# A change to a kernel

A Trainium2 kernel in Tile for eight cores. Each change is traced through the code before it is run; then its result is given, and at the end why.

## The inputs

From the reference program:

~~~python
D_MODEL = 1024
BATCH = 1
SEQ = 512
DEPTH = 1
N_Q_HEADS = 8
N_KV_HEADS = 2
HEAD_DIM = 64
ATTN_WIDTH = N_Q_HEADS * HEAD_DIM
WINDOW = 128
BLOCK = 128
CONV_WIDTH = D_MODEL - ATTN_WIDTH
CONV_K = 3
QKV_COLS = (N_Q_HEADS + 2 * N_KV_HEADS) * HEAD_DIM
IN_COLS = QKV_COLS + 3 * CONV_WIDTH
N_EXPERTS = 32
TOP_K = 4
D_FF = D_MODEL
SWIGLU_ALPHA = 1.702
SWIGLU_LIMIT = 7.0
MOE_BLOCK = 128
EPS = 1e-5
kernel_name = "hymba_conv_swa_sink_alibi_moe"
_drawn_inputs = setup_float32
def setup_float32(seed: int = 0) -> dict:
    key = jax.random.key(0)
    ks = jax.random.split(key, 16)
    f32 = jnp.float32
    nrm = lambda k, shape, scale: jax.random.normal(k, shape, f32) * scale
    return {
        'x': nrm(ks[0], (BATCH, SEQ, D_MODEL), 1.0),
        'g_mix': 1.0 + nrm(ks[1], (DEPTH, D_MODEL), 0.02),
        'w_in': nrm(ks[2], (DEPTH, D_MODEL, IN_COLS), D_MODEL ** -0.5),
        'conv_w': nrm(ks[3], (DEPTH, CONV_K, CONV_WIDTH), CONV_K ** -0.5),
        'sinks': nrm(ks[4], (DEPTH, N_Q_HEADS), 0.5),
        'g_attn_out': 1.0 + nrm(ks[5], (DEPTH, ATTN_WIDTH), 0.02),
        'g_conv_out': 1.0 + nrm(ks[6], (DEPTH, CONV_WIDTH), 0.02),
        'w_out': nrm(ks[7], (DEPTH, D_MODEL, D_MODEL), D_MODEL ** -0.5),
        'g_ffn': 1.0 + nrm(ks[8], (DEPTH, D_MODEL), 0.02),
        'w_router': nrm(ks[9], (DEPTH, D_MODEL, N_EXPERTS), D_MODEL ** -0.5),
        'b_router': nrm(ks[10], (DEPTH, N_EXPERTS), 0.01),
        'w1': nrm(ks[11], (DEPTH, N_EXPERTS, D_MODEL, 2 * D_FF), D_MODEL ** -0.5),
        'b1': nrm(ks[12], (DEPTH, N_EXPERTS, 2 * D_FF), 0.02),
        'w2': nrm(ks[13], (DEPTH, N_EXPERTS, D_FF, D_MODEL), D_FF ** -0.5),
        'b2': nrm(ks[14], (DEPTH, N_EXPERTS, D_MODEL), 0.02),
        'g_final': 1.0 + nrm(ks[15], (D_MODEL,), 0.02),
    }
def setup_float32(seed=0):
    import zlib
    import numpy as np
    out = dict(_drawn_inputs(seed))
    spreads = {}
    factors = {'b1': 6.77, 'b2': 7.859, 'g_final': 2.865}
    for name, (base, spread) in spreads.items():
        noise = np.random.default_rng([zlib.crc32(name.encode()), seed]).standard_normal(out[name].shape)
        drawn = base * np.exp(spread * noise) if base else spread * noise
        out[name] = __import__('jax').numpy.asarray(drawn.astype(out[name].dtype))
    for name, factor in factors.items():
        out[name] = (out[name] * factor).astype(out[name].dtype)
    return out
def setup_inputs():
    return {k: jnp.asarray(v).astype(jnp.bfloat16) for k, v in setup_float32(0).items()}
~~~

## The kernel

This version passes the check below.

~~~python
import math
import numpy as np
import ml_dtypes
import concourse.bass as bass
from concourse import mybir
from concourse import libnrt
AF = mybir.ActivationFunctionType
ALU = mybir.AluOpType
BF = mybir.dt.bfloat16
F32 = mybir.dt.float32
F16 = mybir.dt.float16
EPS = 1e-5
C = 96
ALL = [list(range(8))]
def input_shard_spec():
    ax = ("core_a", "core_b", "hbm")
    return {
        "sinks": (None, ax),
        "conv_w": (None, None, ax),
        "g_attn_out": (None, ax),
        "g_conv_out": (None, ax),
        "w1": (None, ax, None, None),
        "b1": (None, ax, None),
        "w2": (None, ax, None, None),
    }
def _slopes():
    t = np.zeros((8, 128), np.float32)
    for h in range(8):
        t[h] = -8.0 * 2.0 ** (-(h + 1.0))
    return t.reshape(1024, 1)
def kernel(tc, ins, outs):
    nc = tc.nc
    x, w_in, w_out = ins["x"], ins["w_in"], ins["w_out"]
    w1, w2 = ins["w1"], ins["w2"]
    stab = nc.inline_tensor(_slopes(), "stab")
    SYNC = mybir.DependencyInfo(mybir.DependencyClass.Sync, mybir.DependencyReason.DATA)
    with (
        tc.sbuf_pool(name="k", bufs=1) as pool,
        tc.sbuf_pool(name="w", bufs=10) as wpool,
        tc.sbuf_pool(name="d", bufs=2) as dp,
        tc.psum_pool(name="ps", bufs=1) as psp,
    ):
        def T(name, shape, dt=BF, p=pool, tag=None):
            return p.tile(list(shape), dt, name=name, tag=tag or name)
        cnt = [0]
        def P(tag, shape, dt=F32):
            cnt[0] += 1
            return psp.tile(list(shape), dt, name=f"p{cnt[0]}", tag=f"b{tag}")
        mix = T("mix", [128, 8, 128])
        mx = T("mx", [128, 8, 128])
        h_own = T("h_own", [128, 512])
        hall = T("hall", [128, 4, 1024])
        M = T("M", [64, 32])
        G = T("G", [64, 32])
        mkp = T("mkp", [128, 7, 4])
        Gm = T("Gm", [128, 4, 4])
        rs = T("rs", [128, 4, 1024])
        fo = T("fo", [128, 512])
        fin = hall[:].rearrange("p a (b f) -> p (a b) f", b=2)
        with tc.collective(
            replica_groups=ALL,
            shared_outs=[mx[:], hall[:], mkp[:], Gm[:], rs[:]],
            sems=10,
        ) as cc, tc.manual_schedule():
            xs = T("xs", [128, 4, 1024], BF, tag="xs")
            vt = T("vt", [32, 128])
            nc.vector.memset(vt[:], 0.0)
            vt2 = T("vt2", [72, 128])
            small = [
                (vt[0:8, :], ins["g_mix"][0].rearrange("(k p) -> k p", p=128)),
                (vt[8:11, 64:128], ins["conv_w"][0]),
                (vt[11:12, 0:64], ins["g_attn_out"][:, :]),
                (vt[11:12, 64:128], ins["g_conv_out"][:, :]),
            ]
            for t in range(4):
                nc.sync.dma_start(out=xs[:, t, :], in_=x[0, t * 128:(t + 1) * 128, :])
                if t == 1:
                    sp = nc.sync.partition_id()
                    q64 = sp * 64
                    kvo = (sp >> 2) * 64
                if t >= 1:
                    nc.sync.dma_start(out=small[t - 1][0], in_=small[t - 1][1])
            nc.sync.dma_start(out=small[3][0], in_=small[3][1])
            wi = T("wi", [128, 3, 8, 128])
            wv = w_in[0].rearrange("(k p) c -> p k c", p=128)
            slope = T("slope", [128, 1], F32)
            snk_b = T("snk_b", [128, 1])
            for g, (o0, o1) in enumerate(((q64, 1280 + q64), (512 + kvo, 1792 + q64), (640 + kvo, 768 + q64))):
                nc.sync.dma_start(out=wi[:, g, :, 0:64], in_=wv[:, :, bass.ds(o0, 64)])
                nc.sync.dma_start(out=wi[:, g, :, 64:128], in_=wv[:, :, bass.ds(o1, 64)])
                if g == 0:
                    nc.sync.dma_start(out=slope[:], in_=stab[bass.ds(sp * 128, 128), :])
                    nc.sync.dma_start(out=snk_b[:], in_=ins["sinks"][0:1, :].to_broadcast([128, 1]))
            nc.sync.dma_start(out=vt2[0:8, :], in_=ins["g_ffn"][0].rearrange("(k p) -> k p", p=128))
            nc.sync.dma_start(out=vt2[8:72, :], in_=ins["b1"][0].rearrange("e (j p) -> (e j) p", p=128))
            wo = T("wo", [128, 8, 1024], BF, tag="big")
            for cc0 in (0, 4):
                for hh in range(2):
                    r0 = hh * 512 + cc0 * 64
                    nc.sync.dma_start(
                        out=wo[hh * 64:hh * 64 + 64, cc0:cc0 + 4],
                        in_=w_out[0, r0:r0 + 256, :].rearrange("(c p) f -> p c f", p=64),
                    )
            xo = T("xo", [128, 512])
            gfb = T("gfb", [128, 512])
            gfin = T("gfin", [128, 512])
            wr = T("wr", [128, 8, 32])
            nc.sync.dma_start(out=wr[:], in_=ins["w_router"][0].rearrange("(k p) e -> p k e", p=128))
            for hh in range(2):
                cs = slice(hh * 512, hh * 512 + 512)
                rsl = slice(hh * 64, hh * 64 + 64)
                nc.sync.dma_start(out=xo[rsl, :], in_=x[0, bass.ds(q64, 64), cs])
                nc.sync.dma_start(out=gfb[rsl, :], in_=ins["g_ffn"][0:1, cs].to_broadcast([64, 512]))
            brb = T("brb", [64, 32])
            nc.sync.dma_start(out=brb[:], in_=ins["b_router"][0:1, :].to_broadcast([64, 32]))
            b2 = T("b2", [32, 1024])
            ahead = [4]
            wdma, todo, W1, W2 = [], [], {}, {}
            def plan():
                for e in range(4):
                    for ci in range(4):
                        W1[e, ci] = w = wpool.tile([128, 8, 2, 256], BF, name=f"w1_{e}_{ci}", tag="w")
                        for g in range(2):
                            c0 = g * 1024 + ci * 256
                            for kh in range(2):
                                yield (w[:, 4 * kh:4 * kh + 4, g, :],
                                       w1[0, e, kh * 512:kh * 512 + 512, c0:c0 + 256].rearrange("(k p) f -> p k f", p=128))
                    for n in range(2):
                        W2[e, n] = w = wpool.tile([128, 8, 512], BF, name=f"w2_{e}_{n}", tag="w")
                        if e == 3 and n == 1:
                            for ch in range(2):
                                for kh in range(2):
                                    c0 = ch * 256
                                    yield (w[:, 4 * kh:4 * kh + 4, c0:c0 + 256],
                                           w2[0, e, kh * 512:kh * 512 + 512, 512 + c0:768 + c0].rearrange("(k p) f -> p k f", p=128))
                        else:
                            for g in range(4):
                                yield (w[:, 2 * g:2 * g + 2, :],
                                       w2[0, e, g * 256:g * 256 + 256, n * 512:n * 512 + 512].rearrange("(k p) f -> p k f", p=128))
            pieces_left = plan()
            def push(n, after=None):
                for _ in range(n):
                    nxt = next(pieces_left, None)
                    if nxt is None:
                        return
                    i = nc.sync.dma_start(out=nxt[0], in_=nxt[1])
                    if len(wdma) >= ahead[0]:
                        tc.add_manual_dep(i.ins, wdma[-ahead[0]].ins.name, SYNC, reason="pace")
                    if after is not None:
                        tc.add_manual_dep(i.ins, after.ins.name, SYNC, reason="turn")
                        after = None
                    wdma.append(i)
            tiny = T("tiny", [128, 1], F32)
            mhalf = T("mhalf", [128, 2], F32)
            nc.gpsimd.memset(mhalf[:], -0.5)
            nc.scalar.activation(tiny[:], mhalf[:, 0:1], AF.Exp)
            warm = T("warm", [128, 512])
            nc.gpsimd.memset(warm[:], 0.0)
            dif = T("dif", [128, 128], F32)
            nc.gpsimd.iota(dif[:], pattern=[[-1, 128]], base=0, channel_multiplier=1, allow_small_or_imprecise_dtypes=True)
            idb = T("ident", [128, 128])
            idf = T("idf", [128, 128], F32)
            idh = T("idh", [128, 128], F16)
            nc.vector.tensor_scalar(out=idh[:], in0=dif[:], scalar1=0.0, scalar2=None, op0=ALU.is_equal)
            nc.vector.tensor_scalar(out=idb[:], in0=dif[:], scalar1=0.0, scalar2=None, op0=ALU.is_equal)
            ident = idb
            idb = idb[:]
            nc.vector.tensor_scalar(out=idf[:], in0=dif[:], scalar1=0.0, scalar2=None, op0=ALU.is_equal)
            upp_t = T("upp", [128, 128])
            nc.vector.tensor_scalar(out=upp_t[:], in0=dif[:], scalar1=0.0, scalar2=None, op0=ALU.is_le)
            upp = upp_t[:]
            pairf = T("pairf", [128, 128], F32)
            for o in (0, 64):
                nc.vector.tensor_tensor(out=pairf[:, o:o + 64], in0=idf[:, 0:64], in1=idf[:, 64:128], op=ALU.add)
            s16 = T("s16", [128, 16], F32)
            nc.vector.tensor_reduce(out=s16[:], in_=idf[:].rearrange("p (r q) -> p q r", q=16), axis=mybir.AxisListType.X, op=ALU.add)
            dist = T("dist", [128, 256], F32)
            nc.gpsimd.iota(dist[:], pattern=[[-1, 256]], base=128, channel_multiplier=1, allow_small_or_imprecise_dtypes=True)
            bia = T("bia", [128, 256], F32)
            pen = T("pen", [128, 256], F32)
            nc.vector.tensor_scalar(out=pen[:], in0=dist[:], scalar1=0.0, scalar2=-1e30, op0=ALU.is_lt, op1=ALU.mult)
            nc.vector.tensor_scalar(out=bia[:], in0=dist[:], scalar1=128.0, scalar2=-1e30, op0=ALU.is_ge, op1=ALU.mult)
            nc.vector.tensor_tensor(out=pen[:], in0=pen[:], in1=bia[:], op=ALU.add)
            iot = T("iot", [128, C])
            nc.gpsimd.iota(iot[:], pattern=[[1, C]], base=1, channel_multiplier=0, allow_small_or_imprecise_dtypes=True)
            iota = iot[:]
            upad = T("upad", [128, 514])
            nc.gpsimd.memset(upad[64:128, 0:2], 0.0)
            def late_consts():
                nc.gpsimd.memset(ones[:], 1.0)
                nc.gpsimd.memset(mkp[:, 0:3, :], 0.0)
                nc.gpsimd.memset(msk2[:], 0.0)
                nc.gpsimd.memset(msk2[0:64, 0:1], 1.0)
                nc.gpsimd.memset(msk2[64:128, 1:2], 1.0)
                nc.gpsimd.memset(selt[:], 0.0)
                nc.gpsimd.memset(s3[:], 0.0)
                for a in range(4):
                    nc.gpsimd.tensor_copy(out=selt[:, a, 16 * a:16 * a + 16], in_=s16[:])
            ones = T("ones", [128, 128])
            msk2 = T("msk2", [128, 2])
            mask2 = msk2[:]
            selt = T("selt", [128, 4, 64])
            sel = selt[:]
            s3 = T("s3", [128, 2], F32)
            def heat(n, bank=7):
                pw = P(bank, [128, 512])
                for _ in range(n):
                    nc.tensor.matmul(pw[:], lhsT=warm[:, 0:128], rhs=warm[:], start=True, stop=True)
            heat(6)
            vec1 = T("vec1", [128, 32], F32)
            vec = T("vec", [128, 72], F32)
            vecb = T("vecb", [128, 8])
            b1p = T("b1p", [128, 64], F32)
            snk = T("snk", [128, 1], F32)
            dg = T("dg", [128, 3, 64])
            def pow_half(name, m, n, width=1):
                r = T(name + "r", [n, width], F32)
                nc.gpsimd.tensor_tensor(out=r[:], in0=m, in1=mhalf[0:n, 0:width], op=ALU.pow)
                return r
            qkv = T("qkv", [128, 3, 512], F16)
            vn = T("vn", [128, 4, 64], F16)
            sb = T("sb", [128, 4, 257], F32)
            ssq = T("ssq", [128, 4], F32)
            junk = T("junk", [128, 1024])
            xT = T("xT", [128, 8, 512], F16, tag="xT")
            xn, rx = {}, {}
            junkv = T("junkv", [128, 1024])
            def norm_sq(t):
                if t == 1:
                    nc.vector.tensor_tensor_reduce(
                        out=junkv[:], in0=xs[:, t, :], in1=xs[:, t, :], scale=1.0, scalar=0.0,
                        op0=ALU.mult, op1=ALU.add, accum_out=ssq[:, t:t + 1])
                else:
                    nc.scalar.activation(junk[:], xs[:, t, :], AF.Square, accum_out=ssq[:, t:t + 1])
                m = T(f"m{t}", [128, 1], F32)
                nc.gpsimd.tensor_scalar(out=m[:], in0=ssq[:, t:t + 1], scalar1=1.0 / 1024, scalar2=EPS, op0=ALU.mult, op1=ALU.add)
                rx[t] = pow_half(f"r{t}", m[:], 128)
            def norm_x(t):
                xn[t] = T("xn", [128, 1024], F16, dp)
                nc.vector.tensor_scalar(out=xn[t][:], in0=xs[:, t, :], scalar1=rx[t][:, 0:1], scalar2=None, op0=ALU.mult)
            def norm_b(t):
                for half in range(2):
                    pt = P((2 * t + half) % 4, [128, 4, 128], F16)
                    for k in range(4):
                        kk = half * 4 + k
                        nc.tensor.transpose(pt[:, k, :], xn[t][:, kk * 128:(kk + 1) * 128], idh[:])
                    dst = xT[:, half * 4:half * 4 + 4, t * 128:(t + 1) * 128]
                    if half == 0:
                        nc.scalar.activation(dst, pt[:], AF.Copy)
                    else:
                        nc.vector.tensor_copy(out=dst, in_=pt[:])
            def fold(g, eng):
                eng.tensor_tensor(out=wi[:, g].bitcast(F16), in0=wi[:, g], in1=vecb[:].unsqueeze(2).to_broadcast([128, 8, 128]), op=ALU.mult)
            def gemm(g, th):
                for k in range(8):
                    nc.tensor.matmul(pg3[g][:, th * 256:th * 256 + 256], lhsT=wi[:, g, k, :].bitcast(F16), rhs=xT[:, k, th * 256:th * 256 + 256], start=(k == 0), stop=(k == 7))
            norm_sq(0)
            norm_sq(1)
            norm_sq(2)
            pv = P(6, [128, 32], BF)
            nc.tensor.transpose(pv[:], vt[:], idb[0:32, 0:32])
            nc.vector.tensor_copy(out=vec1[:], in_=pv[:])
            nc.vector.tensor_copy(out=vecb[:], in_=vec1[:, 0:8])
            heat(2)
            norm_x(0)
            norm_x(1)
            norm_b(0)
            heat(1)
            norm_sq(3)
            norm_x(2)
            norm_b(1)
            heat(1)
            fold(0, nc.vector)
            norm_x(3)
            norm_b(2)
            norm_b(3)
            fold(1, nc.gpsimd)
            fold(2, nc.vector)
            nc.vector.tensor_copy(out=snk[:], in_=snk_b[:])
            nc.vector.scalar_tensor_tensor(out=bia[:], in0=dist[:], scalar=slope[:, 0:1], in1=pen[:], op0=ALU.mult, op1=ALU.add)
            for k in range(3):
                nc.gpsimd.tensor_scalar(out=dg[64:128, k, :], in0=ident[64:128, 64:128], scalar1=vec1[64:128, 8 + k:9 + k], scalar2=None, op0=ALU.mult)
            nc.gpsimd.tensor_copy(out=sb[:, :, 256:257], in_=snk[:].unsqueeze(1).to_broadcast([128, 4, 1]))
            pg3 = [P(4 + g, [128, 512]) for g in range(3)]
            gemm(0, 0)
            gemm(0, 1)
            nc.scalar.activation(qkv[:, 0, :], pg3[0][:], AF.Copy)
            gemm(1, 0)
            gemm(1, 1)
            nc.vector.tensor_copy(out=qkv[:, 1, :], in_=pg3[1][:])
            gemm(2, 0)
            hi = slice(64, 128)
            pss = [P(0, [128, 2, 256]), P(1, [128, 2, 256])]
            for n in range(4):
                s0, s1 = n * 128, n * 128 + 128
                j0 = 128 if n == 0 else 0
                k0 = s0 if n == 0 else s0 - 128
                nc.tensor.matmul(pss[n // 2][:, n % 2, j0:256], lhsT=qkv[0:64, 0, s0:s1], rhs=qkv[0:64, 1, k0:s1], start=True, stop=True)
            gemm(2, 1)
            nc.gpsimd.tensor_tensor(out=upad[hi, 2:514], in0=qkv[hi, 0, :], in1=qkv[hi, 1, :], op=ALU.mult)
            pes, dens, pTs, pns = {}, {}, {}, {}
            def soft_a(n):
                j0 = 128 if n == 0 else 0
                ps = pss[n // 2][:, n % 2]
                mm = T(f"mm{n}", [128, 1], F32)
                nc.vector.tensor_tensor_reduce(
                    out=sb[:, n, j0:256], in0=ps[:, j0:256], in1=bia[:, j0:256], scale=0.125, scalar=snk[:, 0:1],
                    op0=ALU.add, op1=ALU.max, accum_out=mm[:])
                nm = T(f"nm{n}", [128, 1], F32)
                nc.vector.tensor_scalar(out=nm[:], in0=mm[:], scalar1=-1.0, scalar2=None, op0=ALU.mult)
                pes[n] = T(f"pe{n}", [128, 257], F16)
                dens[n] = T(f"den{n}", [128, 1], F32)
                nc.scalar.activation(pes[n][:, j0:257], sb[:, n, j0:257], AF.Exp, bias=nm[:, 0:1], accum_out=dens[n][:])
            def soft_b(n):
                j0 = 128 if n == 0 else 0
                rden = T(f"rden{n}", [128, 1], F32)
                nc.vector.reciprocal(out=rden[:], in_=dens[n][:])
                pns[n] = T("pn", [128, 256], F16, dp)
                nc.vector.tensor_scalar(out=pns[n][:, j0:256], in0=pes[n][:, j0:256], scalar1=rden[:, 0:1], scalar2=None, op0=ALU.mult)
            def soft_c(n):
                j0 = 128 if n == 0 else 0
                pp = P((3, 7, 5, 0)[n], [128, 256], F16)
                for j in ([1] if n == 0 else [0, 1]):
                    nc.tensor.transpose(pp[:, j * 128:j * 128 + 128], pns[n][:, j * 128:j * 128 + 128], idh[:])
                pTs[n] = T(f"pT{n}", [128, 256], F16)
                if n == 3:
                    nc.vector.tensor_copy(out=pTs[n][:, j0:256], in_=pp[:, j0:256])
                else:
                    nc.scalar.activation(pTs[n][:, j0:256], pp[:, j0:256], AF.Copy)
            soft_a(0)
            soft_a(1)
            nc.scalar.activation(qkv[:, 2, :], pg3[2][:], AF.Copy)
            soft_b(0)
            soft_a(2)
            po = P(2, [128, 4, 64], F16)
            for n in range(4):
                nc.tensor.transpose(po[:, n, :], qkv[0:64, 2, n * 128:n * 128 + 128], idh[0:64, 0:64])
            nc.scalar.activation(vn[:], po[:], AF.Copy)
            py = P(4, [128, 512])
            for k in range(3):
                nc.tensor.matmul(py[hi, :], lhsT=dg[hi, k, :], rhs=upad[hi, k:k + 512], start=(k == 0), stop=(k == 2))
            soft_b(1)
            soft_a(3)
            soft_c(0)
            soft_c(1)
            soft_b(2)
            cm = T("cm", [128, 512], F32)
            cmv = cm[hi, :].rearrange("p (s t) -> p s t", s=8)
            nc.vector.tensor_tensor(out=cm[hi, :], in0=py[hi, :], in1=qkv[hi, 2, :], op=ALU.mult)
            nc.gpsimd.tensor_scalar(out=mix[hi, :, 0:64], in0=cmv, scalar1=vec1[hi, 11:12], scalar2=None, op0=ALU.mult)
            soft_b(3)
            soft_c(2)
            soft_c(3)
            pq = P(1, [64, 512])
            for n in range(4):
                js = [1] if n == 0 else [0, 1]
                for j in js:
                    nc.tensor.matmul(pq[:, n * 128:n * 128 + 128], lhsT=vn[:, n - 1 + j, :], rhs=pTs[n][:, j * 128:j * 128 + 128], start=(j == js[0]), stop=(j == 1))
            pqv = pq[:].rearrange("p (s t) -> p s t", s=8)
            nc.scalar.activation(mix[hi, :, 64:128], cmv, AF.Square)
            nc.scalar.activation(mix[0:64, :, 64:128], pqv, AF.Square)
            nc.vector.tensor_scalar(out=mix[0:64, :, 0:64].bitcast(F16), in0=pqv, scalar1=vec1[0:64, 11:12], scalar2=None, op0=ALU.mult)
            push(14)
            i = cc.remote_dma_broadcast_einops(mx[:], mix[:], remote_sem=cc.sems[0], rearrange="R p S t -> S p R t")
            push(14)
            cc.wait_inc(cc.sems[0], i, acquire=[mx[:]])
            pv2 = P(6, [128, 72], BF)
            nc.tensor.transpose(pv2[:], vt2[:], idb[0:72, 0:72])
            nc.vector.tensor_copy(out=vec[:], in_=pv2[:])
            heat(10)
            late_consts()
            nc.gpsimd.tensor_scalar(out=b1p[:], in0=vec[:, 8:72], scalar1=1.0, scalar2=None, op0=ALU.add)
            pA = P(2, [128, 512])
            pC = P(3, [128, 512])
            psq = P(4, [128, 2])
            for hh in range(2):
                for c_ in range(8):
                    nc.tensor.matmul(psq[64 * hh:64 * hh + 64, :], lhsT=mx[:, c_, 64:128], rhs=mask2, start=(c_ == 0), stop=(c_ == 7))
            for c in range(8):
                for rr, pp in ((0, pA), (1, pC)):
                    for hh in range(2):
                        lh = mx[64 * rr:64 * rr + 64, c, 0:64]
                        nc.tensor.matmul(
                            pp[64 * hh:64 * hh + 64, :], lhsT=lh if rr else lh.bitcast(F16),
                            rhs=wo[64 * rr:64 * rr + 64, c, 512 * hh:512 * hh + 512], start=(c == 0), stop=(c == 7))
            sq2 = T("sq2", [128, 2], F32)
            nc.vector.tensor_scalar(out=sq2[:], in0=psq[:], scalar1=1.0 / 512, scalar2=EPS, op0=ALU.mult, op1=ALU.add)
            wrf = T("wrf", [128, 8, 32], F32)
            nc.vector.tensor_tensor(
                out=wrf[:], in0=wr[:], in1=vec[:, 0:8].unsqueeze(2).to_broadcast([128, 8, 32]), op=ALU.mult)
            rac = pow_half("rac", sq2[:], 128, 2)
            x1 = T("x1", [128, 512], F32)
            xc = T("xc", [128, 512], F32)
            nc.scalar.activation(xc[:], pC[:], AF.Copy, scale=rac[:, 1:2])
            nc.vector.scalar_tensor_tensor(out=x1[:], in0=pA[:], scalar=rac[:, 0:1], in1=xo[:], op0=ALU.mult, op1=ALU.add)
            nc.vector.tensor_tensor(out=x1[:], in0=x1[:], in1=xc[:], op=ALU.add)
            s2 = T("s2", [128, 1], F32)
            nc.scalar.activation(junk[:, 0:512], x1[:], AF.Square, accum_out=s2[:])
            px = P(5, [128, 4, 128])
            for j in range(4):
                nc.tensor.transpose(px[:, j, :], x1[:, j * 128:j * 128 + 128], idf[:])
            pz = P(6, [128, 1])
            nc.tensor.matmul(pz[:], lhsT=pairf[:], rhs=s2[:], start=True, stop=True)
            m2 = T("m2", [128, 1], F32)
            nc.vector.tensor_scalar(out=m2[:], in0=pz[:], scalar1=1.0 / 1024, scalar2=EPS, op0=ALU.mult, op1=ALU.add)
            r2 = pow_half("r2_", m2[:], 128)
            x1T = T("x1T", [128, 4, 128], F32)
            nc.scalar.activation(x1T[:], px[:], AF.Copy)
            nc.vector.scalar_tensor_tensor(out=h_own[:], in0=x1[:], scalar=r2[:, 0:1], in1=gfb[:], op0=ALU.mult, op1=ALU.mult)
            def send_h(hh):
                i = cc.remote_dma_broadcast_einops(
                    hall[:, :, 512 * hh:512 * hh + 512], h_own[64 * hh:64 * hh + 64, :], remote_sem=cc.sems[1 + hh],
                    repeat="R (a q) f -> S (R q) a f", sizes={"a": 4, "q": 16})
                cc.wait_inc(cc.sems[1 + hh], i, acquire=[hall[:, :, 512 * hh:512 * hh + 512]])
            send_h(0)
            pl = P(6, [64, 32])
            for j in range(8):
                hh, jj = divmod(j, 4)
                nc.tensor.matmul(pl[:], lhsT=x1T[:, jj, 64 * hh:64 * hh + 64], rhs=wrf[:, j, :], start=(j == 0), stop=(j == 7))
            lg = T("lg", [64, 32], F32)
            nc.vector.scalar_tensor_tensor(out=lg[:], in0=pl[:], scalar=r2[0:64, 0:1], in1=brb[:], op0=ALU.mult, op1=ALU.add)
            m8 = T("m8", [64, 8], F32)
            nc.vector.max(out=m8[:], in_=lg[:])
            nc.vector.tensor_scalar(out=M[:], in0=lg[:], scalar1=m8[:, 3:4], scalar2=None, op0=ALU.is_ge)
            i = cc.remote_dma_broadcast_einops(
                mkp[:, 3:7, :], M[:], remote_sem=cc.sems[3], rearrange="R (a q) (S e) -> S (R q) a e", sizes={"a": 4, "q": 16})
            cc.wait_inc(cc.sems[3], i, acquire=[mkp[:, 3:7, :]])
            send_h(1)
            push(12)
            for hh in range(2):
                cs = slice(hh * 512, hh * 512 + 512)
                nc.sync.dma_start(out=gfin[hh * 64:hh * 64 + 64, :], in_=ins["g_final"][cs].unsqueeze(0).to_broadcast([64, 512]))
            nc.sync.dma_start(out=b2[:], in_=ins["b2"][0])
            nm0 = T("nm0", [64, 1], F32)
            nc.vector.tensor_scalar(out=nm0[:], in0=m8[:, 0:1], scalar1=-1.0, scalar2=None, op0=ALU.mult)
            eg = T("eg", [64, 32], F32)
            nc.scalar.activation(eg[:], lg[:], AF.Exp, bias=nm0[:, 0:1])
            tiny2 = T("tiny2", [64, 1], F32)
            nc.scalar.activation(tiny2[:], eg[:, 0:1], AF.Sigmoid)
            em = T("em", [64, 32], F32)
            sg_ = T("sg_", [64, 1], F32)
            nc.vector.scalar_tensor_tensor(
                out=em[:], in0=lg[:], scalar=m8[:, 3:4], in1=eg[:], op0=ALU.is_ge, op1=ALU.mult, accum_out=sg_[:])
            rg = T("rg", [64, 1], F32)
            nc.vector.reciprocal(out=rg[:], in_=sg_[:])
            nc.vector.tensor_scalar(out=G[:], in0=em[:], scalar1=rg[:, 0:1], scalar2=None, op0=ALU.mult)
            i = cc.remote_dma_broadcast_einops(
                Gm[:], G[:], remote_sem=cc.sems[4], rearrange="R (a q) (S e) -> S (R q) a e", sizes={"a": 4, "q": 16})
            cc.wait_inc(cc.sems[4], i, acquire=[Gm[:]])
            mk = mkp[:, 3:7, :]
            pc = P(7, [128, 4, 4])
            nc.tensor.matmul(pc[:], lhsT=upp, rhs=mk, start=True, stop=False)
            for a in range(1, 4):
                nc.tensor.matmul(pc[:], lhsT=ones[:], rhs=mkp[:, 3 - a:7 - a, :], start=False, stop=(a == 3))
            pos = T("pos", [128, 4, 4], F32)
            nc.vector.tensor_tensor(out=pos[:], in0=pc[:], in1=mk, op=ALU.mult)
            Pe, PGT = {}, {}
            pgt_all = T("pgt_all", [C, 4, 4, 128], BF, tag="sb")
            Gf = T("Gf", [128, 4, 4], F32)
            GT = T("GT", [32, 64])
            def build_p(e):
                p_ = T("Pe", [128, 4, C], BF, dp)
                for a in range(4):
                    nc.vector.tensor_scalar(out=p_[:, a, :], in0=iota, scalar1=pos[:, a, e:e + 1], scalar2=None, op0=ALU.is_equal)
                Pe[e] = p_
            pgs = {}
            def build_g(e):
                pgs[e] = pg = T("pg", [128, 4, C], BF, dp)
                for a in range(4):
                    nc.vector.tensor_scalar(out=pg[:, a, :], in0=iota, scalar1=pos[:, a, e:e + 1], scalar2=Gf[:, a, e:e + 1], op0=ALU.is_equal, op1=ALU.mult)
            def turn_g(e):
                pg = pgs[e]
                pt = P(6, [C, 4, 128], BF)
                for a in range(4):
                    nc.tensor.transpose(pt[:, a, :], pg[:, a, :], idb)
                g_ = pgt_all[:, e]
                nc.scalar.activation(g_, pt[:], AF.Copy)
                PGT[e] = g_
            def gather(e):
                xg = T("xg", [128, 8, C], BF, dp)
                for half in range(2):
                    pg = P((0, 7)[half], [128, 4, C])
                    for kk in range(4):
                        k = half * 4 + kk
                        for a in range(4):
                            nc.tensor.matmul(pg[:, kk, :], lhsT=hall[:, a, k * 128:k * 128 + 128], rhs=Pe[e][:, a, :], start=(a == 0), stop=(a == 3))
                    if half:
                        nc.scalar.activation(xg[:, 4:8], pg[:], AF.Copy)
                    else:
                        nc.vector.tensor_copy(out=xg[:, 0:4], in_=pg[:])
                return xg
            hb = [0]
            def ffn1(e, xg, extra=()):
                aT = T("aT", [128, 8, C], BF, dp)
                for ci in range(4):
                    if e == 3:
                        comb(ci)
                    hb[0] += 1
                    ph = P(1 + hb[0] % 3, [128, 4, C])
                    for q in range(4):
                        g, jj = divmod(q, 2)
                        for k in range(8):
                            nc.tensor.matmul(ph[:, q, :], lhsT=W1[e, ci][:, k, g, jj * 128:jj * 128 + 128], rhs=xg[:, k, :], start=(k == 0), stop=(k == 7))
                    push(4)
                    gl = T("gl", [128, 2, C], F32, dp)
                    ln = T("ln", [128, 2, C], F32, dp)
                    for jj in range(2):
                        b = e * 16 + 2 * ci + jj
                        nc.vector.tensor_scalar(out=gl[:, jj], in0=ph[:, jj], scalar1=vec[:, 8 + b:9 + b], scalar2=7.0, op0=ALU.add, op1=ALU.min)
                    sg = T("sg", [128, 2, C], F32, dp)
                    nc.scalar.activation(sg[:], gl[:], AF.Sigmoid, scale=1.702)
                    for jj in range(2):
                        b = e * 16 + 2 * ci + jj
                        nc.vector.tensor_scalar(out=ln[:, jj], in0=ph[:, 2 + jj], scalar1=b1p[:, b + 8:b + 9], scalar2=8.0, op0=ALU.add, op1=ALU.min)
                    nc.vector.scalar_tensor_tensor(out=ln[:], in0=ln[:], scalar=-6.0, in1=gl[:], op0=ALU.max, op1=ALU.mult)
                    nc.gpsimd.tensor_tensor(out=aT[:, 2 * ci:2 * ci + 2, :], in0=ln[:], in1=sg[:], op=ALU.mult)
                    for f in extra[ci:ci + 1]:
                        f()
                return aT
            def comb(a):
                for n in range(2):
                    pk = P(6 + n, [128, 512])
                    for f in range(3):
                        nc.tensor.matmul(pk[:], lhsT=PGT[f][:, a, :], rhs=ysb[0:C, f, n * 512:n * 512 + 512], start=(f == 0), stop=(f == 2))
                    dst = accp[:, a, n * 512:n * 512 + 512]
                    if n:
                        nc.scalar.activation(dst, pk[:], AF.Copy)
                    else:
                        nc.vector.tensor_copy(out=dst, in_=pk[:])
            def gates():
                nc.vector.tensor_copy(out=Gf[:], in_=Gm[:])
                pgt = P(6, [32, 64], BF)
                nc.tensor.transpose(pgt[:], G[:], idb[0:64, 0:64])
                nc.vector.tensor_copy(out=GT[:], in_=pgt[:])
            accp = T("accp", [128, 4, 1024], BF, tag="xT")
            part = T("part", [128, 4, 1024], BF, tag="big")
            ysb = T("ysb", [128, 4, 1024], BF, tag="xs")
            def ffn2(e, aT, c0, w, bank, split=False):
                py = P(bank, [C, w])
                n, o = divmod(c0, 512)
                for f in range(8):
                    nc.tensor.matmul(py[:], lhsT=aT[:, f, :], rhs=W2[e, n][:, f, o:o + w], start=(f == 0), stop=(f == 7))
                if n:
                    nc.vector.tensor_copy(out=ysb[0:C, e, c0:c0 + w], in_=py[:])
                else:
                    nc.scalar.activation(ysb[0:C, e, c0:c0 + w], py[:], AF.Copy)
            build_p(0)
            xg = gather(0)
            for e in range(4):
                ex = [lambda e=e: build_p(e + 1) if e < 3 else None,
                      lambda e=e: gates() if e == 0 else build_g(e) if e < 3 else None,
                      lambda e=e: build_g(0) if e == 0 else build_g(3) if e == 2 else None]
                aT = ffn1(e, xg, ex)
                if e < 3:
                    xg = gather(e + 1)
                    turn_g(e)
                    if e == 2:
                        turn_g(3)
                    for n in range(2):
                        ffn2(e, aT, n * 512, 512, 4 + n)
                        push(4)
            x2 = T("x2", [128, 512], F32, tag="cm")
            xg2 = T("xg2", [128, 512], F32, tag="xc")
            pieces = [(0, 512), (512, 256), (768, 256)]
            def evac(k, dst, src):
                if k % 2:
                    nc.scalar.activation(dst, src, AF.Copy)
                else:
                    nc.vector.tensor_copy(out=dst, in_=src)
            late, banks = {}, {}
            def inject(pi):
                c0, w = pieces[pi]
                per = 512 // w
                banks[pi] = []
                for a in range(4):
                    if a % per == 0:
                        banks[pi].append(P(((4, 5, 6, 7), (2, 3), (4, 5))[pi][a // per], [128, per, w]))
                    late[pi, a] = banks[pi][-1][:, a % per]
                    nc.tensor.matmul(late[pi, a], lhsT=idb, rhs=accp[:, a, c0:c0 + w], start=(a % per == 0), stop=False, skip_group_check=True)
            def last(ks, fs):
                for pi in ks:
                    c0, w = pieces[pi]
                    n, o = divmod(c0, 512)
                    for f in fs:
                        nc.tensor.matmul(pys[pi], lhsT=aT[:, f, :], rhs=W2[3, n][:, f, o:o + w], start=(f == 0), stop=(f == 7), skip_group_check=True)
            def keep(pi):
                c0, w = pieces[pi]
                evac(0 if pi else 1, ysb[0:C, 3, c0:c0 + w], pys[pi])
            def finish(pi):
                c0, w = pieces[pi]
                for a in range(4):
                    nc.tensor.matmul(late[pi, a], lhsT=PGT[3][:, a, :], rhs=ysb[0:C, 3, c0:c0 + w], start=False, stop=True, skip_group_check=True)
                    per = 512 // w
                    if a % per == per - 1:
                        b = a // per
                        evac(b, part[:, b * per:b * per + per, c0:c0 + w], banks[pi][b][:])
                i = cc.remote_dma_broadcast_einops(
                    rs[:, :, c0:c0 + w], part[:, :, c0:c0 + w], remote_sem=cc.sems[5 + pi], rearrange="R (S q) a f -> S (R q) a f")
                cc.wait_inc(cc.sems[5 + pi], i, acquire=[rs[:, :, c0:c0 + w]])
            def reduce(pi):
                c0, w = pieces[pi]
                hh, o = divmod(c0, 512)
                rr = slice(64 * hh, 64 * hh + 64)
                z = P((6, 7, 0)[pi], [128, 512])
                zs = z[rr, o:o + w]
                nc.tensor.matmul(zs, lhsT=GT[:], rhs=b2[:, c0:c0 + w], start=True, stop=False)
                for a in range(4):
                    nc.tensor.matmul(zs, lhsT=sel[:, a, :], rhs=rs[:, a, c0:c0 + w], start=False, stop=(a == 3))
                xx = x2[rr, o:o + w]
                nc.vector.tensor_tensor(out=xx, in0=zs, in1=x1[rr, o:o + w], op=ALU.add)
                nc.scalar.activation(junk[rr, o:o + w], xx, AF.Square, accum_out=s3[rr, (1 if pi == 2 else 0):(2 if pi == 2 else 1)])
                nc.gpsimd.tensor_tensor(out=xg2[rr, o:o + w], in0=xx, in1=gfin[rr, o:o + w], op=ALU.mult)
            y0, y1 = P(0, [C, 512]), P(1, [C, 2, 256])
            pys = [y0[:], y1[:, 0], y1[:, 1]]
            inject(0)
            last((0,), range(6))
            inject(1)
            last((0,), (6, 7))
            keep(0)
            last((1,), range(8))
            keep(1)
            finish(0)
            last((2,), range(8))
            keep(2)
            finish(1)
            inject(2)
            finish(2)
            reduce(0)
            reduce(1)
            pzs = P(1, [128, 1])
            nc.tensor.matmul(pzs[:], lhsT=pairf[:], rhs=s3[:, 0:1], start=True, stop=False)
            reduce(2)
            nc.tensor.matmul(pzs[:], lhsT=pairf[:], rhs=s3[:, 1:2], start=False, stop=True)
            m3 = T("m3_", [128, 1], F32)
            nc.vector.tensor_scalar(out=m3[:], in0=pzs[:], scalar1=1.0 / 1024, scalar2=EPS, op0=ALU.mult, op1=ALU.add)
            r3 = pow_half("r3_", m3[:], 128)
            nc.scalar.activation(fo[:, 0:192], xg2[:, 0:192], AF.Copy, scale=r3[:, 0:1])
            nc.vector.tensor_scalar(out=fo[:, 192:512], in0=xg2[:, 192:512], scalar1=r3[:, 0:1], scalar2=None, op0=ALU.mult)
            for arm in tc.SwitchCoreId([mybir.EngineType.Pool], n=128):
                r = arm.logical % 8
                base = arm.logical - r
                tgt = libnrt.CoreAddress.from_physical(libnrt.logical_to_physical_core_id(base, arm.node_id_4))
                cc.remote_dma(
                    fin[:, r, :], fo[:], remote_sem=cc.sems[8 + r // 4], pid=tgt.pnc, routing_id=arm.pa.rid,
                    dma_engine_mask=libnrt.get_dma_mask_from_physical(
                        int(arm) % 128, libnrt.logical_to_physical_core_id(base, arm.node_id_4)))
                if r == 0:
                    for die in range(2):
                        total = sum(
                            libnrt.get_dma_mask_from_physical(
                                libnrt.logical_to_physical_core_id(base + v, arm.node_id_4), int(arm) % 128).bit_count()
                            for v in range(4 * die, 4 * die + 4))
                        cc.wait_inc(cc.sems[8 + die], total, acquire=[fin[:, 4 * die:4 * die + 4]])
        for die in range(2):
            for hh in range(2):
                nc.sync.dma_start(
                    out=outs[0][0, 256 * die:256 * die + 256, hh * 512:hh * 512 + 512].rearrange("(r t) f -> t r f", t=64),
                    in_=fin[64 * hh:64 * hh + 64, 4 * die:4 * die + 4])
~~~

## The check

Each version is built for the chip and then run in the instruction-level simulator with its race detector on. The run must end, and the outputs must be finite and agree with the reference within bounds. A version can fail by a data race, a semaphore race, a deadlock, NaN or inf, wrong values, a read of memory that it has not written, or a refusal by the build. The simulator fills memory that was never written with NaN and refuses most reads of bytes that still belong to an earlier tile. Tile gives a tile its slot at its first write; tiles of one tag take their slots in the order in which the code first writes them, while other ready work may be reordered; a deadlock over slots is found when the kernel is built.

## Change 1, to the kernel above

~~~diff
--- before.py
+++ after.py
@@ -104,13 +104,12 @@
             xo = T("xo", [128, 512])
             gfb = T("gfb", [128, 512])
             gfin = T("gfin", [128, 512])
+            row1 = T("row1", [1, 1024], BF, tag="xc")
+            nc.sync.dma_start(out=row1[:], in_=ins["g_ffn"][:, :])
             wr = T("wr", [128, 8, 32])
             nc.sync.dma_start(out=wr[:], in_=ins["w_router"][0].rearrange("(k p) e -> p k e", p=128))
             for hh in range(2):
-                cs = slice(hh * 512, hh * 512 + 512)
-                rsl = slice(hh * 64, hh * 64 + 64)
-                nc.sync.dma_start(out=xo[rsl, :], in_=x[0, bass.ds(q64, 64), cs])
-                nc.sync.dma_start(out=gfb[rsl, :], in_=ins["g_ffn"][0:1, cs].to_broadcast([64, 512]))
+                nc.sync.dma_start(out=xo[hh * 64:hh * 64 + 64, :], in_=x[0, bass.ds(q64, 64), hh * 512:hh * 512 + 512])
             brb = T("brb", [64, 32])
             nc.sync.dma_start(out=brb[:], in_=ins["b_router"][0:1, :].to_broadcast([64, 32]))
             b2 = T("b2", [32, 1024])
@@ -187,7 +186,6 @@
             upad = T("upad", [128, 514])
             nc.gpsimd.memset(upad[64:128, 0:2], 0.0)
             def late_consts():
-                nc.gpsimd.memset(ones[:], 1.0)
                 nc.gpsimd.memset(mkp[:, 0:3, :], 0.0)
                 nc.gpsimd.memset(msk2[:], 0.0)
                 nc.gpsimd.memset(msk2[0:64, 0:1], 1.0)
@@ -197,6 +195,12 @@
                 for a in range(4):
                     nc.gpsimd.tensor_copy(out=selt[:, a, 16 * a:16 * a + 16], in_=s16[:])
             ones = T("ones", [128, 128])
+            nc.gpsimd.memset(ones[:], 1.0)
+            def spread(row, dst, bank):
+                pb = P(bank, [128, 512])
+                for hh in range(2):
+                    nc.tensor.matmul(pb[64 * hh:64 * hh + 64, :], lhsT=ones[0:1, 0:64], rhs=row[0:1, 512 * hh:512 * hh + 512], start=True, stop=True)
+                nc.scalar.activation(dst[:], pb[:], AF.Copy)
             msk2 = T("msk2", [128, 2])
             mask2 = msk2[:]
             selt = T("selt", [128, 4, 64])
@@ -367,7 +371,8 @@
             pv2 = P(6, [128, 72], BF)
             nc.tensor.transpose(pv2[:], vt2[:], idb[0:72, 0:72])
             nc.vector.tensor_copy(out=vec[:], in_=pv2[:])
-            heat(10)
+            spread(row1, gfb, 5)
+            heat(9)
             late_consts()
             nc.gpsimd.tensor_scalar(out=b1p[:], in0=vec[:, 8:72], scalar1=1.0, scalar2=None, op0=ALU.add)
             pA = P(2, [128, 512])
@@ -427,9 +432,8 @@
             cc.wait_inc(cc.sems[3], i, acquire=[mkp[:, 3:7, :]])
             send_h(1)
             push(12)
-            for hh in range(2):
-                cs = slice(hh * 512, hh * 512 + 512)
-                nc.sync.dma_start(out=gfin[hh * 64:hh * 64 + 64, :], in_=ins["g_final"][cs].unsqueeze(0).to_broadcast([64, 512]))
+            row2 = T("row2", [1, 1024], BF, tag="cm")
+            nc.sync.dma_start(out=row2[:], in_=ins["g_final"][:].unsqueeze(0))
             nc.sync.dma_start(out=b2[:], in_=ins["b2"][0])
             nm0 = T("nm0", [64, 1], F32)
             nc.vector.tensor_scalar(out=nm0[:], in0=m8[:, 0:1], scalar1=-1.0, scalar2=None, op0=ALU.mult)
@@ -454,8 +458,9 @@
                 nc.tensor.matmul(pc[:], lhsT=ones[:], rhs=mkp[:, 3 - a:7 - a, :], start=False, stop=(a == 3))
             pos = T("pos", [128, 4, 4], F32)
             nc.vector.tensor_tensor(out=pos[:], in0=pc[:], in1=mk, op=ALU.mult)
-            Pe, PGT = {}, {}
-            pgt_all = T("pgt_all", [C, 4, 4, 128], BF, tag="sb")
+            Pe = {}
+            pgt = T("pgt", [128, 3, 4, 128], BF, tag="sb")
+            pgall = T("pgall", [128, 4, 384])
             Gf = T("Gf", [128, 4, 4], F32)
             GT = T("GT", [32, 64])
             def build_p(e):
@@ -463,19 +468,32 @@
                 for a in range(4):
                     nc.vector.tensor_scalar(out=p_[:, a, :], in0=iota, scalar1=pos[:, a, e:e + 1], scalar2=None, op0=ALU.is_equal)
                 Pe[e] = p_
-            pgs = {}
+            spots = {
+                0: [(0, 96, 0)],
+                1: [(64, 32, 96), (0, 64, 128)],
+                2: [(0, 64, 192), (64, 32, 352)],
+                3: [(0, 96, 256)],
+            }
             def build_g(e):
-                pgs[e] = pg = T("pg", [128, 4, C], BF, dp)
+                for s0, w, c0 in spots[e]:
+                    for a in range(4):
+                        nc.vector.tensor_scalar(
+                            out=pgall[:, a, c0:c0 + w], in0=iota[:, s0:s0 + w], scalar1=pos[:, a, e:e + 1], scalar2=Gf[:, a, e:e + 1],
+                            op0=ALU.is_equal, op1=ALU.mult)
+            def turn_g(b):
+                pt = P(6, [128, 4, 128], BF)
                 for a in range(4):
-                    nc.vector.tensor_scalar(out=pg[:, a, :], in0=iota, scalar1=pos[:, a, e:e + 1], scalar2=Gf[:, a, e:e + 1], op0=ALU.is_equal, op1=ALU.mult)
-            def turn_g(e):
-                pg = pgs[e]
-                pt = P(6, [C, 4, 128], BF)
-                for a in range(4):
-                    nc.tensor.transpose(pt[:, a, :], pg[:, a, :], idb)
-                g_ = pgt_all[:, e]
-                nc.scalar.activation(g_, pt[:], AF.Copy)
-                PGT[e] = g_
+                    nc.tensor.transpose(pt[:, a, :], pgall[:, a, 128 * b:128 * b + 128], idb)
+                nc.scalar.activation(pgt[:, b], pt[:], AF.Copy)
+            def evac(k, dst, src):
+                if k % 2:
+                    nc.scalar.activation(dst, src, AF.Copy)
+                else:
+                    nc.vector.tensor_copy(out=dst, in_=src)
+            def keep_y(e, src, c0, w, k):
+                for s0, n_, r0 in spots[e]:
+                    b, o = divmod(r0, 128)
+                    evac(k, ysb[o:o + n_, b, c0:c0 + w], src[s0:s0 + n_])
             def gather(e):
                 xg = T("xg", [128, 8, C], BF, dp)
                 for half in range(2):
@@ -517,33 +535,32 @@
                     for f in extra[ci:ci + 1]:
                         f()
                 return aT
+            late, banks = {}, {0: []}
             def comb(a):
-                for n in range(2):
-                    pk = P(6 + n, [128, 512])
-                    for f in range(3):
-                        nc.tensor.matmul(pk[:], lhsT=PGT[f][:, a, :], rhs=ysb[0:C, f, n * 512:n * 512 + 512], start=(f == 0), stop=(f == 2))
-                    dst = accp[:, a, n * 512:n * 512 + 512]
-                    if n:
-                        nc.scalar.activation(dst, pk[:], AF.Copy)
-                    else:
-                        nc.vector.tensor_copy(out=dst, in_=pk[:])
+                pk = P(4 + a, [128, 1, 512])
+                banks[0].append(pk)
+                late[0, a] = pk[:, 0]
+                for b in range(2):
+                    nc.tensor.matmul(pk[:, 0], lhsT=pgt[:, b, a, :], rhs=ysb[:, b, 0:512], start=(b == 0), stop=False, skip_group_check=True)
+                pk = P(0, [128, 512])
+                for b in range(2):
+                    nc.tensor.matmul(pk[:], lhsT=pgt[:, b, a, :], rhs=ysb[:, b, 512:1024], start=(b == 0), stop=(b == 1))
+                evac(a, accp[:, a, :], pk[:])
             def gates():
                 nc.vector.tensor_copy(out=Gf[:], in_=Gm[:])
-                pgt = P(6, [32, 64], BF)
-                nc.tensor.transpose(pgt[:], G[:], idb[0:64, 0:64])
-                nc.vector.tensor_copy(out=GT[:], in_=pgt[:])
-            accp = T("accp", [128, 4, 1024], BF, tag="xT")
+                gt_ = P(6, [32, 64], BF)
+                nc.tensor.transpose(gt_[:], G[:], idb[0:64, 0:64])
+                nc.vector.tensor_copy(out=GT[:], in_=gt_[:])
+                spread(row2, gfin, 6)
+            accp = T("accp", [128, 4, 512], BF, tag="xT")
             part = T("part", [128, 4, 1024], BF, tag="big")
-            ysb = T("ysb", [128, 4, 1024], BF, tag="xs")
+            ysb = T("ysb", [128, 3, 1024], BF, tag="xs")
             def ffn2(e, aT, c0, w, bank, split=False):
                 py = P(bank, [C, w])
                 n, o = divmod(c0, 512)
                 for f in range(8):
                     nc.tensor.matmul(py[:], lhsT=aT[:, f, :], rhs=W2[e, n][:, f, o:o + w], start=(f == 0), stop=(f == 7))
-                if n:
-                    nc.vector.tensor_copy(out=ysb[0:C, e, c0:c0 + w], in_=py[:])
-                else:
-                    nc.scalar.activation(ysb[0:C, e, c0:c0 + w], py[:], AF.Copy)
+                keep_y(e, py, c0, w, n)
             build_p(0)
             xg = gather(0)
             for e in range(4):
@@ -553,30 +570,23 @@
                 aT = ffn1(e, xg, ex)
                 if e < 3:
                     xg = gather(e + 1)
-                    turn_g(e)
-                    if e == 2:
-                        turn_g(3)
+                    for b in ((), (0,), (1, 2))[e]:
+                        turn_g(b)
                     for n in range(2):
                         ffn2(e, aT, n * 512, 512, 4 + n)
                         push(4)
             x2 = T("x2", [128, 512], F32, tag="cm")
             xg2 = T("xg2", [128, 512], F32, tag="xc")
             pieces = [(0, 512), (512, 256), (768, 256)]
-            def evac(k, dst, src):
-                if k % 2:
-                    nc.scalar.activation(dst, src, AF.Copy)
-                else:
-                    nc.vector.tensor_copy(out=dst, in_=src)
-            late, banks = {}, {}
             def inject(pi):
                 c0, w = pieces[pi]
                 per = 512 // w
                 banks[pi] = []
                 for a in range(4):
                     if a % per == 0:
-                        banks[pi].append(P(((4, 5, 6, 7), (2, 3), (4, 5))[pi][a // per], [128, per, w]))
+                        banks[pi].append(P((None, (2, 3), (4, 5))[pi][a // per], [128, per, w]))
                     late[pi, a] = banks[pi][-1][:, a % per]
-                    nc.tensor.matmul(late[pi, a], lhsT=idb, rhs=accp[:, a, c0:c0 + w], start=(a % per == 0), stop=False, skip_group_check=True)
+                    nc.tensor.matmul(late[pi, a], lhsT=idb, rhs=accp[:, a, c0 - 512:c0 - 512 + w], start=(a % per == 0), stop=False, skip_group_check=True)
             def last(ks, fs):
                 for pi in ks:
                     c0, w = pieces[pi]
@@ -585,11 +595,11 @@
                         nc.tensor.matmul(pys[pi], lhsT=aT[:, f, :], rhs=W2[3, n][:, f, o:o + w], start=(f == 0), stop=(f == 7), skip_group_check=True)
             def keep(pi):
                 c0, w = pieces[pi]
-                evac(0 if pi else 1, ysb[0:C, 3, c0:c0 + w], pys[pi])
+                keep_y(3, pys[pi], c0, w, 0 if pi else 1)
             def finish(pi):
                 c0, w = pieces[pi]
                 for a in range(4):
-                    nc.tensor.matmul(late[pi, a], lhsT=PGT[3][:, a, :], rhs=ysb[0:C, 3, c0:c0 + w], start=False, stop=True, skip_group_check=True)
+                    nc.tensor.matmul(late[pi, a], lhsT=pgt[:, 2, a, :], rhs=ysb[:, 2, c0:c0 + w], start=False, stop=True, skip_group_check=True)
                     per = 512 // w
                     if a % per == per - 1:
                         b = a // per
@@ -612,9 +622,8 @@
                 nc.gpsimd.tensor_tensor(out=xg2[rr, o:o + w], in0=xx, in1=gfin[rr, o:o + w], op=ALU.mult)
             y0, y1 = P(0, [C, 512]), P(1, [C, 2, 256])
             pys = [y0[:], y1[:, 0], y1[:, 1]]
-            inject(0)
+            inject(1)
             last((0,), range(6))
-            inject(1)
             last((0,), (6, 7))
             keep(0)
             last((1,), range(8))
@@ -651,8 +660,9 @@
                                 libnrt.logical_to_physical_core_id(base + v, arm.node_id_4), int(arm) % 128).bit_count()
                             for v in range(4 * die, 4 * die + 4))
                         cc.wait_inc(cc.sems[8 + die], total, acquire=[fin[:, 4 * die:4 * die + 4]])
-        for die in range(2):
+        for r0, r1 in ((0, 1), (1, 4), (4, 8)):
             for hh in range(2):
+                hs = slice(64 * hh, 64 * hh + 64)
                 nc.sync.dma_start(
-                    out=outs[0][0, 256 * die:256 * die + 256, hh * 512:hh * 512 + 512].rearrange("(r t) f -> t r f", t=64),
-                    in_=fin[64 * hh:64 * hh + 64, 4 * die:4 * die + 4])
+                    out=outs[0][0, 64 * r0:64 * r1, hh * 512:hh * 512 + 512].rearrange("(r t) f -> t r f", t=64),
+                    in_=fin[hs, r0:r1] if r0 else fo[hs].unsqueeze(1))
~~~

### Trace

1. The diff in order.
 - The `gfb` broadcast DMAs go. `row1` `[1,1024]` (tag "xc") gets `g_ffn`.
 - The `ones` memset moves earlier. `spread` is added: K=1 matmuls, one PSUM bank, an ACT copy.
 - `spread(row1, gfb, 5)` is inserted and `heat(10)` becomes `heat(9)`.
 - The `gfin` DMAs go. `row2` (tag "cm") gets `g_final`.
 - `pgt_all` becomes `pgt` `[128,3,4,128]` (tag "sb"), and `pgall` `[128,4,384]` is new. `spots`, `build_g`, `turn_g` and `keep_y` pack 4×96 slots into 3×128 rows.
 - `comb` opens banks 4..7 for columns 0:512 and uses bank 0 for columns 512:1024.
 - `gates` adds `spread(row2, gfin, 6)`. `accp` and `ysb` shrink.
 - `turn_g` calls move, `inject(0)` goes, and `inject(1)` moves up.
 - `finish` reads block 2.
 - The output is stored as three row ranges, the first from `fo`.

2. Tag "xc": is `row1` overwritten before it is read? The tag's writers in code order are `row1` (SP DMA), `xc` (ACT, from `pC`) and `xg2`. Both matmuls of `spread(row1, …)` stand before the `pA`/`pC` loop, so `xc` waits for a release already ahead of it on PE. `row1` is 2048 B, as is `xc`. Tag "cm" has `cm`, then `row2`, then `x2`. `cm`'s last readers are the `mix` writers, well before the `row2` DMA, and `x2` is first written in `reduce(0)`, after `gates`. No cycle appears.

3. Can `row2`'s DMA be stuck on SP behind weights? Pushes 14+14+12 make 40 pieces, at four per tile: exactly 10 tiles for `bufs=10`, so none waits for a slot. `row2` follows with only `cm` to wait for, and PE reads it at `e=0`, `ci=1`. It arrives.

4. `spread`: `lhsT=ones[0:1, 0:64]` and `row[0:1, …]` both start at partition 0, and the outputs are partitions 0..63 and 64..127 of one bank. Each has `start=True`. Does the second clear the first? The Trainium skill's PSUM page says the clear covers only the quadrants written, so the halves are independent; each is also a finished group. `ones` is filled by Pool before any PE use. 1·g in fp32 cast back to bf16 is exact, and all 128×512 of `gfb` is written. Bank 5 goes next to `px`, after the ACT read. In `gates`, bank 6 goes `gt_`, `pb`, then `turn_g(0)`, in code order.

5. `spots`: does every row of the packing have one writer, and do both sides agree? Columns of `pgall`: e0 0..95; e1 slots 64..95 at 96..127 and slots 0..63 at 128..191; e2 slots 0..63 at 192..255 and slots 64..95 at 352..383; e3 256..351. The union is 0..383 with no overlap. `keep_y` uses `divmod(r0, 128)`: 0→(0,0), 96→(0,96), 128→(1,0), 192→(1,64), 352→(2,96), 256→(2,0). The row and column maps match slot for slot, and all 128 rows of the three blocks are covered.

6. Partition starts: e1 moves PSUM rows 64..95 to SBUF rows 96..127, and e2 moves 0..63 to 64..127. Is such a shift legal? Starts are quadrant boundaries and the counts (32, 64) do not run past 128. The Trainium skill's Vector page tracks input and output start quadrants separately, with a mismatch only holding an instruction back. These copies have one tensor input, and it lies in PSUM, so the two-input hang does not arise.

7. Are tiles turned before they are filled? Extras run after `ci` 0, 1, 2. At e=0: `gates`, then `build_g(0)`. At e=1: `build_g(1)`, then `turn_g(0)`, columns 0..127 (e0 and e1) ready. At e=2: `build_g(2)`, `build_g(3)`, then `turn_g(1)` (128..255) and `turn_g(2)` (256..383). All are filled first.

8. `comb(a)` at e=3 reads blocks 0 and 1 of `ysb`: e0 and e1, and e2's first 64 slots, all evacuated by the `ffn2` calls of e=0..2. Block 2 waits for `finish`, after `keep` wrote e3's rows 0..95; rows 96..127 came from e2. Columns: pieces 0:512, 512:768 and 768:1024 are each kept before their own `finish`. Nothing unwritten enters the K=128 sums.

9. Banks 4..7 now stay open from `comb` to `finish(0)`. Who else writes them meanwhile? Counter `hb` is 13..16 at e=3, giving `1 + hb % 3` = 2, 3, 1, 2. `gather(3)` (banks 0, 7), `turn_g` (6) and `ffn2` (4, 5) came earlier. `inject(1)` takes 2 and 3, `y0` takes 0, `y1` takes 1. No foreign `start` clears an open bank. `comb` bank 0 is reused four times, each after its `evac`; `y0` follows comb(3). `inject(2)` takes 4 and 5 after `finish(0)` drained them; `reduce(0)` takes 6 likewise.

10. Accumulation in piece 0: b=0 starts, b=1 adds, `finish` adds block 2 with `start=False`. Bits remain set, so it adds. Pieces 1 and 2 start with identity times `accp[:, a, c0-512:…]`: 0:256 and 256:512, inside its 512. `evac` takes `[128,1,512]` to `part[:, b:b+1, 0:512]`; shapes agree. `inject` is never called with 0, so its `None` is not indexed and `banks[0]` keeps its four tiles.

11. Space: `pgt` is 3072 B in a 4128 B slot, `ysb` 6144 in 8192, `accp` 4096 in 8192. `pgall` adds 3072 and `pg` in `dp` frees 2×768 = 1536, so growth is 1536 B. The total: pool k about 104736 + 3072, w 81920, d 18944 − 1536, together 207136 B against about 208 KiB. It fits with about 5,700 B spare.

12. Output: rows 0:64 come from `fo[hs].unsqueeze(1)`, `[64,1,512]`, matching the destination. Is `fo` the right block? All cores send `fo` to the base core's `fin[:, r, :]`; the collecting core has r=0, so its own `fo` is slot 0's data. Other cores never had a gathered `fin`, so only the base core's output can count. Ranges 1:4 and 4:8 lie within the two acquired halves; the `remote_dma` sends and counts are unchanged.

13. Names: `cs` and `rsl` have no reader left outside their loops; `gates` renames its temporary to `gt_`, leaving `pgt` to the closure; `evac` and `late` are defined before use.

14. No fault survives. The riskiest access is the `finish(0)` accumulation into banks opened in `comb`, closed by the bank list of step 9; next is the shifted `evac` to partitions 64 and 96, closed by quadrant starts. The forecast is a pass.

Verdict before the run: it passes the check (chance of passing: 87 in 100).

### Result

The version passed the check.

## Why change 1 passed

A near version deadlocked:

~~~text
concourse.bass_interp.DeadlockException: Deadlock detected!
Tile junkv_221 (needed by I-227, InstCustomDveAnt from kernel.py::234) is waiting for a slot of tag 'junkv' (without tag= or offset=, a tile's tag is its name) of pool 'k' (bufs=1); all of that tag's slots are held by row1_156.
If the tiles on a line above must be live at the same time, raise bufs= for their tag or give some of them another tag.
Core 0, ins I-229, InstTensorScalarPtr from kernel.py::240 deadlocked waiting for instruction I-227, InstCustomDveAnt from kernel.py::234 to complete in instruction I-229
[cut]
~~~

From that version to this one:

~~~diff
--- before.py
+++ after.py
@@ -105,5 +105,5 @@
             gfb = T("gfb", [128, 512])
             gfin = T("gfin", [128, 512])
-            row1 = T("row1", [1, 1024], BF, tag="junkv")
+            row1 = T("row1", [1, 1024], BF, tag="xc")
             nc.sync.dma_start(out=row1[:], in_=ins["g_ffn"][:, :])
             wr = T("wr", [128, 8, 32])
@@ -549,7 +549,8 @@
             def gates():
                 nc.vector.tensor_copy(out=Gf[:], in_=Gm[:])
-                pgt = P(6, [32, 64], BF)
-                nc.tensor.transpose(pgt[:], G[:], idb[0:64, 0:64])
-                nc.vector.tensor_copy(out=GT[:], in_=pgt[:])
+                gt_ = P(6, [32, 64], BF)
+                nc.tensor.transpose(gt_[:], G[:], idb[0:64, 0:64])
+                nc.vector.tensor_copy(out=GT[:], in_=gt_[:])
+                spread(row2, gfin, 6)
             accp = T("accp", [128, 4, 512], BF, tag="xT")
             part = T("part", [128, 4, 1024], BF, tag="big")
~~~

`row1` takes its slot early, by an SP DMA, and gives it back only after `spread(row1, gfb, 5)`, whose matmuls stand on PE after those of `norm_b`, the projections and the attention. The `cc.wait_inc` just above it holds no engine, and `spread` reads nothing of `mx`. A `bufs=1` tag is therefore safe for it when no earlier tile of the tag is still to be read after that `spread` and the tag's next tile is first written after it. Here the tag is "xc": `xc` is written from `pC`, whose matmuls follow, and `xg2` later still. The slot is free when each needs it.

The near version used `tag="junkv"`. The message says `junkv_221` waits for the slot held by `row1_156`. `junkv` is written in `norm_sq(1)`, before `norm_x(1)`, and the message's waiting InstTensorScalarPtr, at line 240, is the Pool `tensor_scalar` six lines below the reduce at line 234, which needs its sum. `norm_b(1)` on PE needs that result, and the matmuls of `spread`, the only reader of `row1`, come later on PE. So the release of `row1` waits on `junkv`, and `junkv` on that release. The deciding rule, one slot handed on in first-write order, comes from the task's Tile rules and the message.

The second hunk does not touch this cycle. It adds `spread(row2, gfin, 6)`, the only writer of `gfin`; what the near version would do without it is not run. The rename to `gt_` changes only a name local to `gates`.

The trace in hindsight. One number is off: step 11's 104736 counts `m2` and `nm0` twice, though each name is used for two tiles that share one tag and so one slot. The fit still holds. Step 2 decided it: it names the "xc" writers `row1`, `xc`, `xg2` and places both `spread` matmuls before the `pA`/`pC` loop, the order the near version broke with "junkv". Recounted: 40 pieces fill 10 tiles; `hb` 13 to 16 gives banks 2, 3, 1, 2; `spots` covers 0 to 383 once; 104672 + 3072 + 81920 + 18944 − 1536 = 207072 bytes, about 5,760 spare, with small tiles padded to 32 bytes. Step 6 lists two shifted copies and omits e2's rows 64..95 going to 96..127, also on quadrant starts. The result settles the shifted copies and long-open banks for the simulator only; a chip is not run.

To carry over. When a new tile with a late reader borrows a `bufs=1` tag, check that the tag's next first write comes after that reader and that nothing the reader depends on needs the later tile.
